# A change to a kernel

A Trainium2 kernel in raw Bass. Each change is traced through the code before it is run; then its result is given, and at the end why.

## The inputs

From the reference program:

~~~python
D_MODEL = 1024
BATCH = 1
SEQ = 128
DEPTH = 2
DEC_BATCH = 1
DEC_SEQ = 512
PAST_LEN = 128
GRID_W = 64
H_A = 6
DA = 32
V_A = 2 * DA
W_B = 256
CONV_W = 3
H_C = 6
NOPE_C = 64
ROPE_C = 32
QK_C = NOPE_C + ROPE_C
V_C = 64
Q_RANK = 192
KV_RANK = 128
IN_COLS = 2 * H_A * 2 * DA + H_A * V_A + 3 * W_B + Q_RANK + KV_RANK + ROPE_C
MIX_W = H_A * V_A + W_B + H_C * V_C
D_FF = 2816
N_EXPERTS = 8
TOP_K = 2
MOE_FF = 1024
N_DENSE = (DEPTH + 1) // 2
N_MOE = DEPTH // 2
ROPE_THETA = 10000.0
Q_BLOCK = 128
EPS = 1e-6
F32 = jnp.float32
kernel_name = 'hybrid_diffattn_shortconv_mla_denoise_step'
~~~

The reference program's inputs, by name, type and shape:

~~~text
x_prompt: float32 [1, 128, 1024]
x_sample: float32 [1, 512, 1024]
cache_diff_k: float32 [1, 2, 128, 6, 2, 32]
cache_diff_v: float32 [1, 2, 128, 6, 64]
cache_mla_ckv: float32 [1, 2, 128, 128]
cache_mla_krope: float32 [1, 2, 128, 32]
c: float32 [1, 1024]
c_ctx: float32 [1024]
w_ada: float32 [2, 1024, 6144]
b_ada: float32 [2, 6144]
norm_mix: float32 [2, 1024]
norm_ffn: float32 [2, 1024]
w_in: float32 [2, 1024, 2272]
qnorm_a: float32 [2, 32]
knorm_a: float32 [2, 32]
lambda_q1: float32 [2, 32]
lambda_k1: float32 [2, 32]
lambda_q2: float32 [2, 32]
lambda_k2: float32 [2, 32]
subln_a: float32 [2, 64]
conv_w: float32 [2, 3, 256]
conv_b: float32 [2, 256]
norm_qa: float32 [2, 192]
w_qb: float32 [2, 192, 576]
norm_kva: float32 [2, 128]
w_kb: float32 [2, 128, 384]
w_vb: float32 [2, 128, 384]
qnorm_c: float32 [2, 96]
knorm_c: float32 [2, 96]
w_out: float32 [2, 1024, 1024]
ffn_w_gate: float32 [1, 1024, 2816]
ffn_w_up: float32 [1, 1024, 2816]
ffn_w_down: float32 [1, 2816, 1024]
router_w: float32 [1, 1024, 8]
moe_w_gate: float32 [1, 8, 1024, 1024]
moe_w_up: float32 [1, 8, 1024, 1024]
moe_w_down: float32 [1, 8, 1024, 1024]
~~~

## The kernel

This version passes the check below. Parts that the changes do not touch are left out, as marked.

~~~python
import math
from contextlib import ExitStack
import numpy as np
import concourse.bass as bass
from concourse import mybir
P = 128
D_MODEL, KC = 1024, 8
CTX, LAT = 128, 512
TOK = CTX + LAT
NT = TOK // P
HALF = TOK // 2
DEPTH = 2
HEADS = 6
DA, VA_W = 32, 64
NOPE, ROPE_W = 64, 32
QK = NOPE + ROPE_W
Q_RANK, KV_RANK = 192, 128
QR = Q_RANK // 2
A_W = HEADS * 2 * DA
W_B = 256
C_W = Q_RANK + KV_RANK + ROPE_W
# ... lines 22 to 26 left out
EPS = 1e-6
KEYS = 5 * P
KT_TILES = 6
# ... lines 30 to 42 left out
R_MIX, R_FFN, R_BADA, R_CW, R_CB, R_QA, N_ROWS = 0, 8, 16, 64, 70, 72, 74
G_QA, G_KA, G_SUB, G_KV, G_QC, G_KC, G_W = 0, 32, 64, 128, 256, 352, 448
M_SHIFT1, M_SCALE1, M_GATE1, M_SHIFT2, M_SCALE2, M_GATE2 = 0, 8, 16, 24, 32, 40
NORMS = 31
# ... lines 47 to 54 left out
class Chain:
    def __init__(self, engine, sem):
        self.engine, self.sem, self.n, self.offset = engine, sem, 0, 0
    def then(self, instruction):
        self.n += 1
        instruction.then_inc(self.sem, 1)
        self.engine.wait_ge(self.sem, self.n + self.offset)
# ... lines 62 to 67 left out
def trunk_program(nc, I, O):
# ... lines 69 to 72 left out
    with ctx:
        def at(name, shape, offset, dt=f32):
            return nc.alloc_sbuf_tensor_at(name, shape, dt, offset=nc_base + offset)
        OFF_X, OFF_RAW, OFF_SPLIT, OFF_H = 0, 20480, 53248, 86016
        OFF_R = OFF_H + 40960
        OFF_QC, OFF_E, OFF_OB = OFF_R + 35328, OFF_R + 46848, OFF_R + 62208
        OFF_U = OFF_R + 67328
        OFF_CN = OFF_U + 3200
# ... lines 81 to 87 left out
        KCn = at("KCn", [P, KT_TILES, HEADS, QK], OFF_H + 18432)
# ... lines 89 to 92 left out
        QA = at("QA", [P, NT, A_W], OFF_R)
        KA = at("KA", [P, KT_TILES, A_W], OFF_R + 7680)
        VA = at("VA", [P, KT_TILES, 2, A_W], OFF_R + 16896, f32r)
        rope_a = at("rope_a", [P, A_W], OFF_R + 16896)
        QC = at("QC", [P, NT, HEADS, QK], OFF_QC)
# ... lines 98 to 105 left out
        rstdT = at("rstdT", [P, TOK], OFF_U)
        sqn = at("sqn", [P, HEADS * QK], OFF_U)
        CC = at("CC", [P, KV_RANK + ROPE_W], OFF_U + 2560)
        HM = at("HM", [P, 2, TOK], OFF_U + 5120)
        CN = at("CN", [P, NT, C_W], OFF_CN)
# ... lines 111 to 133 left out
        def small(name, width, dt=f32):
            t = at(name, [P, width], s_off[0], dt)
            s_off[0] += -(-width * 4 // 32) * 32
            return t
        ident, ones = small("ident", P), small("ones", P)
        MOD = small("MOD", DEPTH * 48 * 2)[:, :].rearrange("p (l m v) -> p l m v", l=DEPTH, v=2)
        GS = small("GS", DEPTH * 2 * KC * 2)[:, :].rearrange("p (l n k v) -> p l n k v", l=DEPTH, n=2, v=2)
        VEC = small("VEC", DEPTH * N_ROWS)[:, :].rearrange("p (l r) -> p l r", l=DEPTH)
        ROPE = small("ROPE", 4 * 64)[:, :].rearrange("p (t s d) -> p t s d", t=4, s=2)
# ... lines 143 to 151 stand in the diff
        names = ("const_ready small_loaded x_loaded x_turned x_stored vec_turned vec_stored silu_c "
# ... lines 153 to 159 stand in the diff
                 "subln_done mix_turned mix_hi mix_lo conv_hi conv_lo act_ready act_hi act_lo "
                 "router_loaded router_hi router_lo logits_ready top_ready top_exp comb_ready comb_turned comb_stored "
                 "y_turned y_storedA y_storedB dve act pool iota_ready").split()
        S = {n: ctx.enter_context(nc.semaphore(n)) for n in names}
# ... lines 164 to 170 left out
            return 16 * (n // RAW_SLOTS + 1) + extra
        def layer_rounds(l):
# ... lines 173 to 178 stand in the diff
        @block.sync
        def _(sp):
            def free_slot(n, value=None):
# ... lines 182 to 186 left out
                else:
                    sp.wait_ge(S["split_lo"], m - N_ADA + 1 + (0 if value is None else value))
# ... lines 189 to 270 left out
        def _(pool):
            ch = Chain(pool, S["pool"])
            nc.gpsimd.memset(ones[:, :], 1.0).then_inc(S["const_ready"], 1)
            nc.gpsimd.memset(VR[:, :, :], 0.0).then_inc(S["const_ready"], 1)
# ... lines 275 to 281 stand in the diff
            for l in range(DEPTH):
                for col, name, n in ((G_QA, "qnorm_a", DA), (G_KA, "knorm_a", DA), (G_SUB, "subln_a", VA_W),
                                     (G_KV, "norm_kva", KV_RANK), (G_QC, "qnorm_c", QK), (G_KC, "knorm_c", QK)):
                    pool.dma_start(GR[:, l, col:col + n], I[name][l:l + 1, :].broadcast_to([P, n])).then_inc(
                        S["lam_in"], 16)
                for i, name in enumerate(("lambda_q1", "lambda_k1", "lambda_q2", "lambda_k2")):
                    pool.dma_start(LB[:, l, i, :], I[name][l:l + 1, :].broadcast_to([P, DA])).then_inc(
# ... lines 289 to 291 left out
            def gain_rope(l, buf, t, groups, d, col, scratch, rotate):
# ... lines 293 to 295 left out
                if not rotate:
                    ins.then_inc(S["roped"], 1)
# ... lines 298 to 303 left out
                for s in range(2):
                    ins = nc.gpsimd.tensor_tensor(
                        out[:, :, :, s, :], pairs[:, :, :, 1 - s, :],
                        sin[:, :, s, :].unsqueeze(1).broadcast_to([P, groups, 2, 8]), ALU.mult)
                ch.then(ins)
                ch.then(nc.gpsimd.tensor_tensor(tail, tail, cos.unsqueeze(1).broadcast_to([P, groups, ROPE_W]),
# ... lines 310 to 333 stand in the diff
                    if g == 1 and t == 0:
                        pool.wait_ge(S["roped"], l * 21 + NT + 1)
                        pool.dma_start(O["new_diff_k"][0, l].rearrange("s h c d -> s (h c d)"),
                                       KA[:, 0, :]).then_inc(S["stores"], 16)
                        stores += 16
                pool.wait_ge(S["roped"], l * 21 + 2 * NT)
                pool.wait_ge(S["cache_loaded"], (l + 1) * 64)
                for t in range(KT_TILES):
                    if t < NT:
                        pool.wait_ge(S["proj_free"], l * 20 + 2 * NT + t + 1)
                    if t == 0:
                        pool.dma_start(O["new_diff_v"][0, l].rearrange("s h e -> s (h e)"),
                                       VN[:, 0, :]).then_inc(S["stores"], 16)
                        stores += 16
                    ch.then(nc.gpsimd.tensor_copy(VA[:, t, 0, :], VN[:, t, :]))
# ... lines 349 to 377 stand in the diff
                dst = O["y_prompt"][0] if t == 0 else O["y_sample"][0, (t - 1) * P:t * P]
                pool.dma_start(dst, xn[:, t, :]).then_inc(S["stores"], 16)
                stores += 16
            pool.wait_ge(S["stores"], stores)
        N_ROW_LOADS = 10 * DEPTH + 1
        def unit_width(l, k):
            if U_QKV <= k < U_LATENT:
                return 4 * (A_W if k < U_QKV + 6 else C_W)
# ... lines 386 to 392 stand in the diff
            split_hi(base + 3)
            split_hi(base + 4)
            act.wait_ge(set_free[0], products_before(base, 0) + 2)
            if l:
                act.wait_ge(S["stores"], l * 64)
            act.dma_start(KA[:, 5, :], I["cache_diff_k"][0, l].rearrange("s h c d -> s (h c d)")).then_inc(
# ... lines 399 to 401 left out
            act.dma_start(CC[:, 0:KV_RANK], I["cache_mla_ckv"][0, l]).then_inc(S["cache_loaded"], 16)
            act.dma_start(CC[:, KV_RANK:], I["cache_mla_krope"][0, l]).then_inc(S["cache_loaded"], 16)
            for g in range(4):
                split_hi(base + U_QKV + 2 * g + 2)
                for t in range(NT):
# ... lines 407 to 411 left out
                    dst, w = ((QA[:, t, :], A_W), (KA[:, t, :], A_W), (VN[:, t, :], A_W), (CN[:, t, :], C_W))[g]
                    A.copy(dst, PS[:, m % 8, 0:w]).then_inc(S["proj_free"], 1)
                    if g < 2:
# ... lines 415 to 428 stand in the diff
            act.wait_ge(S["v_split"], 6 * (l + 1))
            def turned_hi(t):
                act.wait_ge(S["ct_turned"], l * KT_TILES + t + 1)
                bank = PS[:, t % 2, :]
                if t < NT:
                    for j in range(2):
                        A.activation(CQT[t % 2][:, 0, j, :], bank[0:QR, j * P:(j + 1) * P], ACT.Identity,
                                     scale=VEC[0:QR, l, R_QA + j:R_QA + j + 1])
                A.copy(CKT[t % 2][:, 0, :], bank[:, 2 * P:3 * P]).then_inc(S["ct_hi"], 1)
            turned_hi(0)
            for t in range(KT_TILES):
# ... lines 440 to 448 left out
                A.copy(VC[:, t, 0, :], PS[:, 5, 0:A_W]).then_inc(S["lat_k"], 1)
                if t < NT:
                    act.wait_ge(S["lat_q"], l * NT + t + 1)
                    squares(QC[:, t, :, :], HEADS * QK, HEADS).then_inc(S["nsq_ready"], 1)
                    nsq[0] += 1
# ... lines 454 to 459 stand in the diff
            def head_items(comps, head, item0, score0):
                def exps(ti):
                    par = (head + ti) % 2
                    cols = KEYS if TILE_ORDER[ti] else P
                    for c in range(comps):
                        slot = c if comps == 2 else par
                        act.wait_ge(S["max_ready"], score0 + comps * ti + c + 1)
# ... lines 467 to 471 left out
                        A.activation(out, src, ACT.Exp, bias=NM[:, 2 * par + c:2 * par + c + 1],
                                     accum_out=SM[:, 2 * par + c:2 * par + c + 1]).then_inc(S["exp_ready"], 1)
                exps(0)
                for ti in range(NT):
                    if ti + 1 < NT:
# ... lines 477 to 483 stand in the diff
                    h = i * 2 + s
                    item0 = h * NT + l * 60
                    for buf, stack, rows in ((QA, QS[s], (0, 2)), (KA, KS, (0, 1))):
                        src = buf[:, :, bass.ds(h * 2 * DA, 2 * DA)].rearrange("p t (c d) -> p t c d", c=2)
# ... lines 488 to 490 left out
                    for g in (0, 2, 4):
# ... lines 492 to 495 left out
                        A.copy(dst[:, first:first + n], PS[:, 0, 0:n]).then_inc(S["turnA"], 1)
                    head_items(2, s, item0, h * 10 + l * 90)
            with act.Fori(0, HEADS // 2) as i:
                for s in range(2):
                    h = i * 2 + s
                    item0 = h * NT + l * 60 + 30
                    act.wait_ge(S["o_ready"], item0)
                    A.copy(CS[:, 0:NT, :], QC[:, :, bass.ds(h, 1), :].rearrange("p t a d -> p t (a d)")).then_inc(
                        S["lstack_q"], 1)
                    for g in range(3):
                        act.wait_ge(S["lturned"], h * 3 + l * 18 + g + 1)
                        n = min(512, 11 * P - 512 * g)
                        A.copy(LT[s][:, 0, 512 * g:512 * g + n], PS[0:QK, g % 2, 0:n]).then_inc(S["lt_hi"], 1)
                    head_items(1, s, item0, h * NT + l * 90 + 60)
            act.wait_ge(S["o_stored"], (l + 1) * 60)
            split_hi(base + U_OUT)
            A.copy(MIX[:, 0, 3:5, :], CONV[:, :, :]).then_inc(S["conv_hi"], 1)
# ... lines 513 to 518 stand in the diff
                A.copy(MIX[:, 0, 5 * i:5 * i + 3, t * P:(t + 1) * P],
                       PS[:, i, 0:3 * P].rearrange("p (c n) -> p c n", c=3)).then_inc(S["mix_hi"], 1)
            for k in range(1, 6):
                split_hi(base + U_OUT + k)
            if l == 1:
# ... lines 524 to 526 left out
                A.copy(RWS[:, 0, :], RW[:, :]).then_inc(S["router_hi"], 1)
        def ffn_act(A, act, l, base, split_hi):
            rounds, tail = layer_rounds(l)
            acts0 = 0 if l == 0 else 4 * DENSE_ROUNDS + TAIL_PAIRS
            def round_(r, u0, pairs, extra, ahead):
                d_pairs, d_u = extra
                for k in range(2 * pairs + 4):
                    if k < 2 * pairs:
# ... lines 535 to 540 left out
                        else:
# ... lines 542 to 547 left out
                            A.copy(ACTB[:, 0, 2 * j:2 * j + 2, :], AT[:, :, :]).then_inc(S["act_hi"], 1)
# ... lines 549 to 559 left out
        def _(act):
            A = nc.scalar
            def split_hi(u, r=None):
# ... lines 563 to 569 left out
                if k == U_LATENT:
                    qw = 2 * HEADS * QK
                    A.copy(WL[0:QR, 0, 0:qw], src[0:QR, 0:qw])
                    A.copy(WL[:, 0, qw:SMALL_W], src[:, qw:SMALL_W]).then_inc(S["split_hi"], 1)
                    return
                w = unit_width(int(u >= LAYER_U[1]), k)
                A.copy(split[u % 2][:, 0, 0:w], src[:, 0:w]).then_inc(S["split_hi"], 1)
            act.wait_ge(S["vec_stored"], 1)
            A.activation(CSIL, CSIL, ACT.Silu).then_inc(S["silu_c"], 1)
            act.wait_ge(S["lam_summed"], 1)
            A.activation(LTMP[:, :], LTMP[:, :], ACT.Exp).then_inc(S["lam_exp"], 1)
            act.wait_ge(S["setup_done"], 1)
            split_hi(0)
            split_hi(1)
            nsq = [0]
            def squares(src, n, g=None, accum=None):
                if nsq[0]:
                    act.wait_ge(S["nsq_used"], nsq[0])
# ... lines 588 to 593 stand in the diff
                    q = 2 * l + norm
                    if q == 0:
# ... lines 596 to 600 left out
                            act.wait_ge(set_free[s], products_before(last, s))
                    for kc in range(KC):
# ... lines 603 to 608 stand in the diff
                        act.wait_ge(S["hm_ready"], q * KC + kc + 1)
                        for v, a, b in V_RANGES:
                            sh = MOD[:, l, (M_SHIFT1, M_SHIFT2)[norm] + kc, v:v + 1]
# ... lines 612 to 618 stand in the diff
                            A.activation(GT[:, :, 1:2], GT[:, :, 0:1], ACT.Exp).then_inc(S["top_exp"], 1)
                        ffn_act(A, act, l, base, split_hi)
# ... lines 621 to 645 stand in the diff
                bank = PS[:, t % 2, :]
                if t < NT:
# ... lines 648 to 654 left out
            for t in range(KT_TILES):
                if t + 1 < KT_TILES:
                    turned_lo(t + 1)
# ... lines 658 to 667 stand in the diff
                    for c in range(comps):
                        slot = c if comps == 2 else par
                        dve.wait_ge(S["scored"], score0 + comps * ti + c + 1)
# ... lines 671 to 677 left out
                for ti in range(NT):
# ... lines 679 to 682 left out
                    dve.wait_ge(S["exp_ready"], score0 + comps * (ti + 1))
                    ch.then(V.reciprocal(RC[:, 2 * par:2 * par + comps], SM[:, 2 * par:2 * par + comps]))
                    if comps == 2:
                        ch.then(V.tensor_scalar(CNEG[:, par:par + 1], RC[:, 2 * par + 1:2 * par + 2],
                                                SM[:, 2 * par:2 * par + 1], LAM[:, l:l + 1], ALU.mult, ALU.mult))
                        V.scalar_tensor_tensor(out=E[:, par, 0, 0:cols], in0=E[:, par, 1, 0:cols],
                                               scalar=CNEG[:, par:par + 1], in1=E[:, par, 0, 0:cols],
                                               op0=ALU.mult, op1=ALU.add).then_inc(S["w_ready"], 1)
                    dve.wait_ge(S["pt_hi"], item0 + ti + 1)
                    V.tensor_tensor(PTL[:, 0:cols], PSF[:, 3072:3072 + cols], PTH[:, 0:cols].bitcast(f32),
                                    ALU.subtract).then_inc(S["pt_lo"], 1)
                    dve.wait_ge(S["o_ready"], item0 + ti + 1)
                    V.tensor_scalar(store(TILE_ORDER[ti]), PS[:, par, 0:VA_W],
                                    RC[:, 2 * par:2 * par + 1], None, ALU.mult).then_inc(S["o_stored"], 1)
            dve.wait_ge(S["roped"], (l + 1) * 21)
            dve.wait_ge(S["cache_loaded"], (l + 1) * 64)
            with dve.Fori(0, HEADS // 2) as i:
                start = ch.begin(i * 20)
                for s in range(2):
# ... lines 702 to 709 left out
                    for g in (1, 3, 5):
# ... lines 711 to 713 left out
                        V.tensor_copy(dst[:, first:first + 512], PS[:, 1, :]).then_inc(S["turnB"], 1)
# ... lines 715 to 717 left out
            with dve.Fori(0, HEADS // 2) as i:
                start = ch.begin(i * 10)
                for s in range(2):
                    h = i * 2 + s
                    dve.wait_ge(S["o_ready"], h * NT + l * 60 + 30)
                    V.tensor_copy(CS[:, NT:, :], KCn[:, :, bass.ds(h, 1), :].rearrange("p t a d -> p t (a d)")).then_inc(
# ... lines 724 to 732 left out
                ch.end(start, 10, HEADS // 2)
            dve.wait_ge(S["o_stored"], (l + 1) * 60)
            split_lo(base + U_OUT)
# ... lines 736 to 745 stand in the diff
                V.tensor_tensor(MIX[:, 1, 5 * i:5 * i + 3, t * P:(t + 1) * P],
                                PS[:, i, 0:3 * P].rearrange("p (c n) -> p c n", c=3),
                                MIX[:, 0, 5 * i:5 * i + 3, t * P:(t + 1) * P].bitcast(f32), ALU.subtract).then_inc(
                    S["mix_lo"], 1)
            split_lo(base + U_OUT + 1)
        def router_dve(V, dve, ch):
            dve.wait_ge(S["router_hi"], 1)
            V.tensor_tensor(RWS[:, 1, :], RW[:, :], RWS[:, 0, :].bitcast(f32), ALU.subtract).then_inc(S["router_lo"], 1)
            dve.wait_ge(S["logits_ready"], 1)
            ch.then(V.tensor_copy(LG[:, :, :].rearrange("p t e -> p (t e)"), PS[:, 2, 0:NT * EXPERTS]))
            for t in range(NT):
                ch.then(V.max(TOP[:, t, :], LG[:, t, :]))
                ch.then(V.max_index(IDX[:, t, :], TOP[:, t, :], LG[:, t, :]))
# ... lines 759 to 769 left out
            V.tensor_tensor(CB[:, 0, :, :], CB[:, 0, :, :], CB[:, 1, :, :], ALU.add).then_inc(S["comb_ready"], 1)
# ... lines 771 to 774 left out
        def ffn_dve(V, dve, ch, l, base, split_lo, gated_add):
            rounds, tail = layer_rounds(l)
            acts0 = 0 if l == 0 else 4 * DENSE_ROUNDS + TAIL_PAIRS
            def round_(r, e, u0, pairs, extra, ahead):
                d_pairs, d_u = extra
                n_units = 2 * pairs + 4
                for k in range(n_units):
                    if k < 2 * pairs:
                        j = k // 2
                        if k % 2:
# ... lines 785 to 788 left out
                            V.tensor_tensor(at_, sg, PS[:, 4:8, 0:HALF], ALU.mult).then_inc(set_free[1], 1)
                            dve.wait_ge(set_free[1], sets(u0 + k, r, 1) + 1)
                            if l == 1:
                                w = COMB[:, e:e + 1, :] if r is None else COMB[:, bass.ds(e, 1), :]
                                V.tensor_tensor(AT[:, :, :], AT[:, :, :], w.broadcast_to([P, 2, TOK]),
                                                ALU.mult).then_inc(S["act_ready"], 1)
# ... lines 795 to 812 left out
        def _(dve):
            V = nc.vector
            ch = Chain(dve, S["dve"])
            def split_lo(u, r=None):
                n = N_ADA + u
                dve.wait_ge(S["split_hi"], u + 1 + (0 if r is None else r * ROUND))
                k = u - LAYER_U[1] if u >= LAYER_U[1] else u
                src = raw[n % RAW_SLOTS]
                if k == U_LATENT:
                    qw = 2 * HEADS * QK
                    V.tensor_tensor(WL[0:QR, 1, 0:qw], src[0:QR, 0:qw], WL[0:QR, 0, 0:qw].bitcast(f32), ALU.subtract)
                    V.tensor_tensor(WL[:, 1, qw:SMALL_W], src[:, qw:SMALL_W], WL[:, 0, qw:SMALL_W].bitcast(f32),
                                    ALU.subtract).then_inc(S["split_lo"], 1)
                    return
                w = unit_width(int(u >= LAYER_U[1]), k)
                V.tensor_tensor(split[u % 2][:, 1, 0:w], src[:, 0:w], split[u % 2][:, 0, 0:w].bitcast(f32),
                                ALU.subtract).then_inc(S["split_lo"], 1)
# ... lines 830 to 853 left out
            for l in range(DEPTH):
                dve.wait_ge(S["ada_used"], (l + 1) * ADA_UNITS)
                bias = VEC[:, l, R_BADA:R_BADA + 48].unsqueeze(2).broadcast_to([P, 48, 2])
                ch.then(V.tensor_tensor(MOD[:, l, :, :], PS[:, 3 + l, 0:96].rearrange("p (m v) -> p m v", v=2),
                                        bias, ALU.add))
                for norm, m in ((0, M_SCALE1), (1, M_SCALE2)):
# ... lines 860 to 864 left out
                    else:
                        ch.then(ins)
            dve.wait_ge(S["mod_ready"], 1)
# ... lines 868 to 886 stand in the diff
                        for v, a, b in HALVES[hf]:
                            k = chunks + c
                            x = xT[:, k, hf * HALF + a:hf * HALF + b]
                            ins = V.scalar_tensor_tensor(out=x, in0=PS[:, 4 * (u % 2) + 2 * c + hf, a:b],
                                                         scalar=MOD[:, l, gate + k, v:v + 1], in1=x,
                                                         op0=ALU.mult, op1=ALU.add)
                ins.then_inc(set_free[u % 2], 1)
            for l in range(DEPTH):
# ... lines 895 to 904 stand in the diff
                                dve.wait_ge(S["h_lo"], q * KC + kc - 1)
                            for v, a, b in V_RANGES:
# ... lines 907 to 920 left out
                    if norm == 0:
# ... lines 922 to 925 left out
                        V.tensor_tensor(uu, uu, PS[:, 4:8, 0:HALF], ALU.mult).then_inc(set_free[1], 1)
                        dve.wait_ge(set_free[1], products_before(base, 1) + 1)
                        split_lo(base + 3)
                        for c in range(2):
# ... lines 930 to 932 left out
                            for a, b, w in ((0, CTX, CTX), (CTX, TOK, GRID_W)):
# ... lines 934 to 937 left out
                                ch.then(V.scalar_tensor_tensor(out=dst[:, :, 0:w - 1], in0=src[:, :, 1:w],
                                                               scalar=tap[2], in1=dst[:, :, 0:w - 1], op0=ALU.mult,
                                                               op1=ALU.add))
                        dve.wait_ge(S["unit_used"], base + 3)
# ... lines 942 to 948 stand in the diff
                            gated_add(l, M_GATE1, u, 2 * j)
                            split_lo(u + 2)
# ... lines 951 to 957 left out
        def mixer_pe(T, pe, l, base, turn, product):
# ... lines 959 to 964 left out
            for g in range(4):
                w_ = A_W if g < 3 else C_W
                for half in range(2):
                    u = base + U_QKV + 2 * g + half
                    pe.wait_ge(S["split_lo"], u + 1)
# ... lines 970 to 983 left out
            def turn_c(t):
                if t >= 2:
                    pe.wait_ge(S["ct_lo"], l * KT_TILES + t - 1)
                if t < NT:
                    pe.wait_ge(S["nsq_used"], l * NORMS + 2 * NT + t + 1)
                    for j in range(2):
                        turn(PS[0:QR, t % 2, j * P:(j + 1) * P], CN[:, t, j * QR:(j + 1) * QR])
                    kv = CN[:, t, Q_RANK:Q_RANK + KV_RANK]
                else:
                    pe.wait_ge(S["cache_loaded"], (l + 1) * 64)
                    kv = CC[:, 0:KV_RANK]
                turn(PS[:, t % 2, 2 * P:3 * P], kv).then_inc(S["ct_turned"], 1)
            pe.wait_ge(S["split_lo"], base + U_LATENT + 1)
# ... lines 997 to 1021 left out
            def head_items(comps, head, item0, score0, scores, V, v_at):
                def score(ti):
                    par = (head + ti) % 2
                    t = TILE_ORDER[ti]
                    for c in range(comps):
                        slot = c if comps == 2 else par
                        if comps * ti + c >= 2:
                            pe.wait_ge(S["exp_ready"], score0 + comps * ti + c - 1)
# ... lines 1030 to 1033 left out
                for ti in range(NT):
# ... lines 1035 to 1037 left out
                    if comps == 2:
                        pe.wait_ge(S["w_ready"], item0 - l * 30 + ti + 1)
                    else:
                        pe.wait_ge(S["exp_ready"], score0 + ti + 1)
# ... lines 1042 to 1045 left out
                    pe.wait_ge(S["pt_lo"], item0 + ti + 1)
                    if ti >= 2:
                        pe.wait_ge(S["o_stored"], item0 + ti - 1)
                    for j in range(n):
                        tile_ = 1 + j if t else 0
                        for pt, s_ in ((PTH, 0), (PTH, 1), (PTL, 0)):
                            ins = T.matmul(PS[:, par, 0:VA_W], pt[:, j * P:(j + 1) * P],
# ... lines 1053 to 1067 stand in the diff
                                       stack[:, j % tiles, j // tiles, :, :].rearrange("p a d -> p (a d)"))
                        ins.then_inc(S["turned"], 1)
                    pe.wait_ge(S["turnA"], h * 3 + l * 18 + 3)
                    pe.wait_ge(S["turnB"], h * 3 + l * 18 + 3)
# ... lines 1072 to 1077 left out
            with pe.Fori(0, HEADS // 2) as i:
                for s in range(2):
# ... lines 1080 to 1088 stand in the diff
                    pe.wait_ge(S["lt_lo"], h * 3 + l * 18 + 3)
                    def scores(c, t, hf, out, s=s):
                        first = TOK + (P + hf * HALF if t else 0)
# ... lines 1092 to 1098 left out
            pe.wait_ge(S["o_stored"], (l + 1) * 60)
# ... lines 1100 to 1152 left out
        def _(pe):
# ... lines 1154 to 1156 left out
            def product(u, k_chunks, A, r=None, cols=256):
                pe.wait_ge(S["split_lo"], u + 1 + (0 if r is None else r * ROUND))
# ... lines 1159 to 1177 left out
            pe.wait_ge(S["small_loaded"], 16 * (2 + 6 * DEPTH))
# ... lines 1179 to 1195 left out
            for l in range(DEPTH):
                base = LAYER_U[l]
                for norm in range(2):
                    q = 2 * l + norm
                    for kc in range(KC):
# ... lines 1201 to 1204 left out
                        ins.then_inc(S["sq_used"], 1)
# ... lines 1206 to 1242 left out
    arrays, I, O = {}, {}, {}
# ... lines 1244 to 1246 left out
        I[name] = nc.dram_tensor("in_" + name, a.shape, mybir.dt.from_np(a.dtype), kind="ExternalInput").ap()
# ... lines 1248 to 1250 left out
    for name, shape in _OUTPUTS:
# ... lines 1252 to 1255 left out
~~~

## The check

Each version is built for the chip and then run in the instruction-level simulator with its race detector on. The run must end, and the outputs must be finite and agree with the reference within bounds. A version can fail by a data race, a semaphore race, a deadlock, NaN or inf, wrong values, a read of memory that it has not written, or a refusal by the build. The simulator fills memory that was never written with NaN and refuses most reads of bytes that still belong to an earlier tile.

## Change 1, to the kernel above

~~~diff
--- before.py
+++ after.py
@@ -143,9 +143,9 @@
         GR = small("GR", DEPTH * G_W)[:, :].rearrange("p (l g) -> p l g", l=DEPTH)
         CSIL = small("CSIL", 2 * KC)[:, :].rearrange("p (v k) -> p k v", v=2)
         LAM, LTMP = small("LAM", DEPTH), small("LTMP", DEPTH * 2)
-        SS, SSC = small("SS", 12), small("SSC", 2)
+        SS, SSC = small("SS", 24), small("SSC", 4)
         NM, SM, RC, CNEG = small("NM", 4), small("SM", 4), small("RC", 4), small("CNEG", 2)
-        iota8, minus_half = small("iota8", 8), small("minus_half", 1)
+        iota8, eps = small("iota8", 8), small("eps", 1)
         assert nc_base + s_off[0] <= nc.sbuf_usable_end, (nc_base + s_off[0], nc.sbuf_usable_end)
         PS = ctx.enter_context(nc.psum_tensor("PS", [P, 8, 512], f32))
         PSF = PS[:, :, :].rearrange("p b n -> p (b n)")
@@ -153,7 +153,7 @@
                  "ada_used mod_ready lam_in lam_summed lam_exp setup_done "
                  "split_hi split_lo unit_used sq_ready sq_used hm_ready h_hi h_lo "
                  "setA_free setB_free proj_ready proj_free "
-                 "nsq_ready nsq_used means_ready rms_ready x_means x_rstd normed roped v_split cache_loaded stores "
+                 "nsq_ready nsq_used root_ready x_root eps_ready normed roped v_split cache_loaded stores "
                  "ct_turned ct_hi ct_lo lat_ready lat_q lat_k v_lo subln_gained "
                  "stack_hi stack_lo turned turnA turnB scored max_ready exp_ready w_ready pt_ready "
                  "pt_hi pt_lo o_ready o_stored lstack_q lstack_k lturned lt_hi lt_lo "
@@ -173,6 +173,7 @@
             return (DENSE_ROUNDS, TAIL_PAIRS) if l == 0 else (EXPERTS, 0)
         V_RANGES = [(0, 0, CTX), (1, CTX, TOK)]
         HALVES = [[(0, 0, CTX), (1, CTX, HALF)], [(1, 0, HALF)]]
+        root_at = [l * NORMS + m + 1 for l in range(DEPTH) for m in range(NORMS) if not 2 * NT <= m < 3 * NT]
         def sets(u, r, parity):
             n = products_before(u, parity)
             return n if r is None else r * (ROUND // 2) + n
@@ -275,7 +276,7 @@
             ch.then(nc.gpsimd.memset(ident[:, :], 0.0))
             nc.gpsimd.affine_select(out=ident[:, :], in_=ident[:, :], compare_op=ALU.not_equal, fill=1.0, base=0,
                                     pattern=[[-1, P]], channel_multiplier=1).then_inc(S["const_ready"], 1)
-            nc.gpsimd.memset(minus_half[:, :], -0.5).then_inc(S["iota_ready"], 1)
+            nc.gpsimd.memset(eps[:, :], EPS).then_inc(S["eps_ready"], 1)
             for e in range(8):
                 nc.gpsimd.memset(iota8[:, e:e + 1], float(e)).then_inc(S["iota_ready"], 1)
             n_rows = 0
@@ -310,24 +311,12 @@
                                                 ALU.mult))
                 nc.gpsimd.tensor_tensor(tail, tail, scratch, ALU.add).then_inc(S["roped"], 1)
             pool.wait_ge(S["setup_done"], 1)
-            pool.wait_ge(S["iota_ready"], 9)
+            pool.wait_ge(S["iota_ready"], 8)
             stores = 0
-            def x_power(q):
-                pool.wait_ge(S["x_means"], q + 1)
-                nc.gpsimd.tensor_tensor(rstdT[:, :], rstdT[:, :], minus_half[:, 0:1].broadcast_to([P, TOK]),
-                                        ALU.pow).then_inc(S["x_rstd"], 1)
             for l in range(DEPTH):
-                def power(m, sums):
-                    pool.wait_ge(S["means_ready"], l * NORMS + m + 1)
-                    nc.gpsimd.tensor_tensor(sums, sums, minus_half[:, 0:1].broadcast_to([P, sums.shape[1]]),
-                                            ALU.pow).then_inc(S["rms_ready"], 1)
-                x_power(2 * l)
-                power(0, SS[:, 0:2 * HEADS])
                 for m in range(2 * NT):
                     g, t = m // NT, m % NT
                     buf = QA if g == 0 else KA
-                    if m + 1 < 2 * NT:
-                        power(m + 1, SS[:, 0:2 * HEADS])
                     pool.wait_ge(S["normed"], l * 21 + m + 1)
                     gain_rope(l, buf[:, t, :].rearrange("p (g d) -> p g d", d=DA), t, 2 * HEADS, DA,
                               (G_QA, G_KA)[g], rope_a[:, :].rearrange("p (g d) -> p g d", d=DA), t > 0)
@@ -349,29 +338,20 @@
                     nc.gpsimd.tensor_tensor(VA[:, t, 1, :], VN[:, t, :], VA[:, t, 0, :].bitcast(f32),
                                             ALU.subtract).then_inc(S["v_split"], 1)
                 pool.wait_ge(S["stores"], stores)
-                for t in range(NT):
-                    power(2 * NT + t, SSC[:, :])
                 pool.wait_ge(S["nsq_used"], l * NORMS + 2 * NT + 1)
                 pool.dma_start(O["new_mla_ckv"][0, l], CN[:, 0, Q_RANK:Q_RANK + KV_RANK]).then_inc(S["stores"], 16)
                 pool.dma_start(O["new_mla_krope"][0, l], CN[:, 0, Q_RANK + KV_RANK:C_W]).then_inc(S["stores"], 16)
                 stores += 32
                 tiles = [(i % 2, i // 2) for i in range(2 * NT)] + [(1, NT)]
-                power(3 * NT, SS[:, 0:HEADS])
                 for i, (k, t) in enumerate(tiles):
-                    if i + 1 < len(tiles):
-                        power(3 * NT + i + 1, SS[:, 0:HEADS])
                     pool.wait_ge(S["normed"], l * 21 + 2 * NT + i + 1)
                     gain_rope(l, KCn[:, t, :, :] if k else QC[:, t, :, :], t, HEADS, QK, G_KC if k else G_QC,
                               rope_c[:, :, :], 0 < t < 5)
-                power(NORMS - NT, SS[:, 0:HEADS])
                 for t in range(NT):
-                    if t + 1 < NT:
-                        power(NORMS - NT + t + 1, SS[:, 0:HEADS])
                     pool.wait_ge(S["subln_done"], l * NT + t + 1)
                     v = QA[:, t, :].rearrange("p (h e) -> p h e", e=VA_W)
                     gain = GR[:, l, G_SUB:G_SUB + VA_W].unsqueeze(1).broadcast_to([P, HEADS, VA_W])
                     nc.gpsimd.tensor_tensor(v, v, gain, ALU.mult).then_inc(S["subln_gained"], 1)
-                x_power(2 * l + 1)
             for t in range(NT):
                 pool.wait_ge(S["y_storedA"], t + 1)
                 pool.wait_ge(S["y_storedB"], t + 1)
@@ -386,7 +366,7 @@
             if l == 0 and k >= U_FFN + DENSE_ROUNDS * ROUND + 2 * TAIL_PAIRS:
                 return TAIL_FF // P * 256
             return UNIT
-        def mixer_act(A, act, l, base, split_hi, squares, nsq):
+        def mixer_act(A, act, l, base, split_hi, squares, nsq, root):
             act.wait_ge(S["unit_used"], base + 1)
             A.copy(UU[:, :, :].rearrange("p c (h n) -> p (c h) n", h=2), PS[:, 0:4, 0:HALF]).then_inc(S["setA_free"], 1)
             split_hi(base + 2)
@@ -415,14 +395,23 @@
                         act.wait_ge(S["proj_free"], l * 20 + m + 1)
                         squares(dst, A_W).then_inc(S["nsq_ready"], 1)
                         nsq[0] += 1
+                        if t:
+                            root(2 * HEADS, DA)
+                if g < 2:
+                    root(2 * HEADS, DA)
                 if g < 3:
                     split_hi(base + U_QKV + 2 * g + 3)
             act.wait_ge(S["proj_free"], l * 20 + 20)
             for t in range(NT):
-                squares(CN[:, t, 0:Q_RANK], Q_RANK, accum=SSC[:, 0:1]).then_inc(S["act"], 1)
-                act.wait_ge(S["act"], l * NT + t + 1)
+                ssq = SSC[:, 2 * (t % 2):2 * (t % 2) + 2]
+                squares(CN[:, t, 0:Q_RANK], Q_RANK, accum=ssq[:, 0:1]).then_inc(S["act"], 1)
+                act.wait_ge(S["act"], 2 * (l * NT + t) + 1)
                 A.activation(sqn[:, 0:KV_RANK], CN[:, t, Q_RANK:Q_RANK + KV_RANK], ACT.Square,
-                             accum_out=SSC[:, 1:2]).then_inc(S["nsq_ready"], 1)
+                             accum_out=ssq[:, 1:2]).then_inc(S["act"], 1)
+                act.wait_ge(S["act"], 2 * (l * NT + t) + 2)
+                A.activation(ssq[:, 0:1], ssq[:, 0:1], ACT.Sqrt, bias=eps[:, :], scale=1.0 / Q_RANK)
+                A.activation(ssq[:, 1:2], ssq[:, 1:2], ACT.Sqrt, bias=eps[:, :], scale=1.0 / KV_RANK).then_inc(
+                    S["nsq_ready"], 1)
                 nsq[0] += 1
             act.wait_ge(S["unit_used"], base + U_LATENT)
             act.wait_ge(S["stores"], l * 64 + 32)
@@ -454,6 +443,9 @@
                 act.wait_ge(S["lat_k"], l * KT_TILES + t + 1)
                 squares(KCn[:, t, :, :], HEADS * QK, HEADS).then_inc(S["nsq_ready"], 1)
                 nsq[0] += 1
+                if t < NT:
+                    root(HEADS, QK)
+                root(HEADS, QK)
             act.wait_ge(S["roped"], (l + 1) * 21)
             act.wait_ge(S["cache_loaded"], (l + 1) * 64)
             act.wait_ge(S["stores"], (l + 1) * 64)
@@ -477,7 +469,8 @@
                         exps(ti + 1)
                     cols = KEYS if TILE_ORDER[ti] else P
                     act.wait_ge(S["pt_ready"], item0 + ti + 1)
-                    act.wait_ge(S["o_ready"], item0 + ti)
+                    if ti:
+                        act.wait_ge(S["o_ready"], item0 + ti)
                     A.copy(PTH[:, 0:cols], PSF[:, 3072:3072 + cols]).then_inc(S["pt_hi"], 1)
             with act.Fori(0, HEADS // 2) as i:
                 for s in range(2):
@@ -513,6 +506,9 @@
             for t in range(NT):
                 squares(QA[:, t, :], A_W).then_inc(S["nsq_ready"], 1)
                 nsq[0] += 1
+                if t:
+                    root(HEADS, VA_W)
+            root(HEADS, VA_W)
             for w in range(2 * NT):
                 t, i = w // 2, w % 2
                 act.wait_ge(S["mix_turned"], l * 10 + w + 1)
@@ -588,6 +584,13 @@
                 ins = A.activation(sqn[:, 0:n] if g is None else sqn[:, 0:n].rearrange("p (g d) -> p g d", g=g), src,
                                    ACT.Square, **({} if accum is None else {"accum_out": accum}))
                 return ins
+            nroot = [0]
+            def root(g, d):
+                m = nroot[0] % 2
+                act.wait_ge(S["nsq_used"], root_at[nroot[0]])
+                sums = SS[:, 12 * m:12 * m + g]
+                A.activation(sums, sums, ACT.Sqrt, bias=eps[:, :], scale=1.0 / d).then_inc(S["root_ready"], 1)
+                nroot[0] += 1
             for l in range(DEPTH):
                 base = LAYER_U[l]
                 for norm in range(2):
@@ -603,6 +606,9 @@
                         if kc >= 2:
                             act.wait_ge(S["sq_used"], q * KC + kc - 1)
                         A.activation(HM[:, kc % 2, :], xT[:, kc, :], ACT.Square).then_inc(S["sq_ready"], 1)
+                    act.wait_ge(S["sq_used"], (q + 1) * KC)
+                    A.activation(rstdT[:, :].rearrange("p (h n) -> p h n", h=2), PS[:, 0:2, 0:HALF], ACT.Sqrt,
+                                 bias=eps[:, :], scale=1.0 / D_MODEL).then_inc(S["x_root"], 1)
                     if q == 0:
                         act.wait_ge(S["mod_ready"], 1)
                     for kc in range(KC):
@@ -612,7 +618,7 @@
                             ins = A.activation(H[:, 0, kc, a:b], HM[:, kc % 2, a:b], ACT.Identity, bias=sh)
                         ins.then_inc(S["h_hi"], 1)
                     if norm == 0:
-                        mixer_act(A, act, l, base, split_hi, squares, nsq)
+                        mixer_act(A, act, l, base, split_hi, squares, nsq, root)
                     else:
                         if l == 1:
                             act.wait_ge(S["top_ready"], 1)
@@ -621,25 +627,27 @@
             for t in range(NT):
                 act.wait_ge(S["y_turned"], 2 * t + 1)
                 A.copy(xn[:, t, 0:512], PS[:, 0, :]).then_inc(S["y_storedA"], 1)
-        def mixer_dve(V, dve, ch, l, base, split_lo, group_norm, row_norm, nsq):
+        def mixer_dve(V, dve, ch, l, base, split_lo, sums, finish, nsq):
             for g in range(4):
                 split_lo(base + U_QKV + 2 * g + 2)
                 if g < 2:
-                    for t in range(NT):
-                        x = (QA, KA)[g][:, t, :].rearrange("p (g d) -> p g d", d=DA)
-                        group_norm(x, 2 * HEADS, DA, (S["normed"], l * 21 + g * NT + t) if g + t else None).then_inc(S["normed"], 1)
+                    for t in range(NT + 1):
+                        n = l * 21 + g * NT
+                        if t < NT:
+                            sums(2 * HEADS, DA, (S["normed"], n + t - 1) if g * NT + t > 1 else None)
+                        if t:
+                            finish((QA, KA)[g][:, t - 1, :].rearrange("p (g d) -> p g d", d=DA)).then_inc(
+                                S["normed"], 1)
                 if g < 3:
                     split_lo(base + U_QKV + 2 * g + 3)
             for t in range(NT):
                 dve.wait_ge(S["nsq_ready"], nsq[0] + 1)
                 nsq[0] += 1
-                V.tensor_scalar(SSC[:, 0:1], SSC[:, 0:1], 1.0 / Q_RANK, EPS, ALU.mult, ALU.add)
-                V.tensor_scalar(SSC[:, 1:2], SSC[:, 1:2], 1.0 / KV_RANK, EPS, ALU.mult, ALU.add).then_inc(
-                    S["means_ready"], 1)
-                dve.wait_ge(S["rms_ready"], nsq[0])
-                V.tensor_scalar(CN[:, t, 0:Q_RANK], CN[:, t, 0:Q_RANK], SSC[:, 0:1], None, ALU.mult)
+                r = SSC[:, 2 * (t % 2):2 * (t % 2) + 2]
+                ch.then(V.reciprocal(r, r))
+                V.tensor_scalar(CN[:, t, 0:Q_RANK], CN[:, t, 0:Q_RANK], r[:, 0:1], None, ALU.mult)
                 kv = CN[:, t, Q_RANK:Q_RANK + KV_RANK]
-                V.scalar_tensor_tensor(out=kv, in0=kv, scalar=SSC[:, 1:2], in1=GR[:, l, G_KV:G_KV + KV_RANK],
+                V.scalar_tensor_tensor(out=kv, in0=kv, scalar=r[:, 1:2], in1=GR[:, l, G_KV:G_KV + KV_RANK],
                                        op0=ALU.mult, op1=ALU.mult).then_inc(S["nsq_used"], 1)
             def turned_lo(t):
                 dve.wait_ge(S["ct_hi"], l * KT_TILES + t + 1)
@@ -658,10 +666,13 @@
                 dve.wait_ge(S["lat_k"], l * KT_TILES + t + 1)
                 V.tensor_tensor(VC[:, t, 1, :], PS[:, 5, 0:A_W], VC[:, t, 0, :].bitcast(f32), ALU.subtract).then_inc(
                     S["v_lo"], 1)
+                n = l * 21 + 2 * NT + 2 * t
                 if t < NT:
-                    group_norm(QC[:, t, :, :], HEADS, QK, (S["normed"], l * 21 + 2 * NT + 2 * t)).then_inc(S["normed"], 1)
-                group_norm(KCn[:, t, :, :], HEADS, QK,
-                           (S["normed"], l * 21 + 2 * NT + min(2 * t + 1, 2 * NT))).then_inc(S["normed"], 1)
+                    sums(HEADS, QK, (S["normed"], n))
+                sums(HEADS, QK, (S["normed"], n))
+                if t < NT:
+                    finish(QC[:, t, :, :]).then_inc(S["normed"], 1)
+                finish(KCn[:, t, :, :]).then_inc(S["normed"], 1)
             def head_items(comps, head, item0, score0, store):
                 def maxima(ti):
                     par = (head + ti) % 2
@@ -736,10 +747,11 @@
             dve.wait_ge(S["conv_hi"], l + 1)
             V.tensor_tensor(MIX[:, 1, 3:5, :], CONV[:, :, :], MIX[:, 0, 3:5, :].bitcast(f32), ALU.subtract).then_inc(
                 S["conv_lo"], 1)
-            for t in range(NT):
-                group_norm(QA[:, t, :].rearrange("p (h e) -> p h e", e=VA_W), HEADS, VA_W,
-                           (S["subln_done"], l * NT + t) if t else (S["normed"], (l + 1) * 21)).then_inc(
-                    S["subln_done"], 1)
+            for t in range(NT + 1):
+                if t < NT:
+                    sums(HEADS, VA_W, (S["subln_done"], l * NT + t - 1) if t > 1 else (S["normed"], (l + 1) * 21))
+                if t:
+                    finish(QA[:, t - 1, :].rearrange("p (h e) -> p h e", e=VA_W)).then_inc(S["subln_done"], 1)
             for w in range(2 * NT):
                 t, i = w // 2, w % 2
                 dve.wait_ge(S["mix_hi"], l * 10 + w + 1)
@@ -868,19 +880,24 @@
             split_lo(0)
             split_lo(1)
             nsq = [0]
-            def row_norm(sums, scale_n):
-                V.tensor_scalar(sums, sums, 1.0 / scale_n, EPS, ALU.mult, ALU.add).then_inc(S["means_ready"], 1)
-                dve.wait_ge(S["rms_ready"], nsq[0])
-            def group_norm(x, g, d, former=None):
+            nroot = [0, 0]
+            def sums(g, d, former=None):
                 if former is not None:
                     dve.wait_ge(*former)
                 dve.wait_ge(S["nsq_ready"], nsq[0] + 1)
                 nsq[0] += 1
-                V.tensor_reduce(SS[:, 0:g], sqn[:, 0:g * d].rearrange("p (g d) -> p g d", g=g), op=ALU.add,
+                m = nroot[0] % 2
+                V.tensor_reduce(SS[:, 12 * m:12 * m + g], sqn[:, 0:g * d].rearrange("p (g d) -> p g d", g=g), op=ALU.add,
                                 axis=AX.X).then_inc(S["nsq_used"], 1)
-                dve.wait_ge(S["nsq_used"], nsq[0])
-                row_norm(SS[:, 0:g], d)
-                return V.tensor_tensor(x, x, SS[:, 0:g].unsqueeze(2).broadcast_to([P, g, d]), ALU.mult)
+                nroot[0] += 1
+            def finish(x):
+                g, d = x.shape[1], x.shape[2]
+                m = nroot[1] % 2
+                nroot[1] += 1
+                dve.wait_ge(S["root_ready"], nroot[1])
+                r = SS[:, 12 * m:12 * m + g]
+                ch.then(V.reciprocal(r, r))
+                return V.tensor_tensor(x, x, r.unsqueeze(2).broadcast_to([P, g, d]), ALU.mult)
             def gated_add(l, gate, u, chunks):
                 for c in range(2):
                     for hf in range(2):
@@ -895,10 +912,8 @@
                 base = LAYER_U[l]
                 for norm in range(2):
                     q = 2 * l + norm
-                    dve.wait_ge(S["sq_used"], (q + 1) * KC)
-                    V.tensor_scalar(rstdT[:, :].rearrange("p (h n) -> p h n", h=2), PS[:, 0:2, 0:HALF],
-                                    1.0 / D_MODEL, EPS, ALU.mult, ALU.add).then_inc(S["x_means"], 1)
-                    dve.wait_ge(S["x_rstd"], q + 1)
+                    dve.wait_ge(S["x_root"], q + 1)
+                    ch.then(V.reciprocal(rstdT[:, :], rstdT[:, :]))
                     for kc in range(KC + 1):
                         if kc < KC:
                             if kc >= 2:
@@ -942,7 +957,7 @@
                         cv = CONV[:, :, :].rearrange("p c (h n) -> p (c h) n", h=2)
                         V.tensor_tensor(cv, cv, PS[:, 0:4, 0:HALF], ALU.mult).then_inc(set_free[0], 1)
                         split_lo(base + 4)
-                        mixer_dve(V, dve, ch, l, base, split_lo, group_norm, row_norm, nsq)
+                        mixer_dve(V, dve, ch, l, base, split_lo, sums, finish, nsq)
                         for j in range(4):
                             u = base + U_OUT + j
                             dve.wait_ge(S["unit_used"], u + 1)
@@ -1053,15 +1068,15 @@
                                            V[:, tile_, s_, v_at], start=(j == 0 and s_ == 0 and pt is PTH),
                                            stop=(j == n - 1 and pt is PTL))
                     ins.then_inc(S["o_ready"], 1)
+                pe.wait_ge(S["o_stored"], item0 + NT)
             pe.wait_ge(S["v_split"], (l + 1) * 6)
             with pe.Fori(0, HEADS // 2) as i:
                 for s in range(2):
                     h = i * 2 + s
                     pe.wait_ge(S["stack_lo"], h + l * HEADS + 1)
-                    pe.wait_ge(S["o_stored"], h * NT + l * 60)
                     for g in range(6):
-                        count = S[("turnA", "turnB")[g % 2]]
-                        pe.wait_ge(count, h * 3 + l * 18 + g // 2)
+                        if g >= 2:
+                            pe.wait_ge(S[("turnA", "turnB")[g % 2]], h * 3 + l * 18 + g // 2)
                         stack, tiles, first = (QS[s], NT, 4 * g) if g < 3 else (KS, KT_TILES, 4 * (g - 3))
                         for j in range(first, min(first + 4, 2 * tiles)):
                             ins = turn(PS[:, g % 2, (j - first) * P:(j - first + 1) * P],
@@ -1080,9 +1095,9 @@
                     h = i * 2 + s
                     pe.wait_ge(S["lstack_q"], h + l * HEADS + 1)
                     pe.wait_ge(S["lstack_k"], h + l * HEADS + 1)
-                    pe.wait_ge(S["o_stored"], h * NT + l * 60 + 30)
                     for g in range(3):
-                        pe.wait_ge(S["lt_lo"], h * 3 + l * 18 + (1 if g == 2 else 0))
+                        if g == 2:
+                            pe.wait_ge(S["lt_lo"], h * 3 + l * 18 + 1)
                         for j in range(4 * g, min(4 * g + 4, NT + KT_TILES)):
                             ins = turn(PS[0:QK, g % 2, (j - 4 * g) * P:(j - 4 * g + 1) * P], CS[:, j, :])
                         ins.then_inc(S["lturned"], 1)
~~~

### Trace

1. The hunks in order.
 - Small tensors: `SS` 12 to 24 columns, `SSC` 2 to 4, `minus_half` becomes `eps`.
 - Names: `means_ready rms_ready x_means x_rstd` go; `root_ready x_root eps_ready` come.
 - `root_at`: a list of `nsq_used` thresholds.
 - Pool setup: memset of `eps` with `eps_ready`; the `iota_ready` wait goes from 9 to 8.
 - Pool body: every `power` and `x_power` goes.
 - ACT: `root` on `SS` halves, Sqrt on `SSC` pairs, Sqrt of PS banks 0:2 into `rstdT`, and a guard `if ti:` on the `o_ready` wait.
 - DVE: `sums`/`finish` replace `group_norm`; reciprocals on `SS`, `SSC`, `rstdT`.
 - PE: `o_stored` wait moved to the end of a head; `turnA`, `turnB`, `lt_lo` waits thinned.

2. Space. `small` rounds to 32 bytes: `SS` goes from 64 to 96, `SSC` stays 32, `eps` equals `minus_half`. Growth is 32 bytes per partition; the total cannot be formed and the growth is small.

3. `root_at` counts. NT=5, NORMS=31: m in 0..9 and 15..30 gives 26 entries per layer, skipping the five CN norms 10..14. Entry 0 is 1, entry 9 is 10, entry 10 is 16, entry 26 (layer 1) is 32. `root` calls per layer: 5+5, then 2*5+1=11, then 5, total 26. They match.

4. Q/K norms, slots of `SS`. `sums(t)` uses slot nroot%2 and must follow `finish(t-2)`. Its wait is `normed >= n + t - 1`.
 - g=0, t=2: wait 1, which is `finish(0)`.
 - g=1, t=0: n=5, wait 4, `finish` of g=0 t=3; nroot 5 reuses the slot of nroot 3.
 - g=1, t=4: wait 8, `finish` of g=1 t=2.
 - Layer 1, t=0 and 1 have no wait; they reuse the slots of nroot 24 and 25, the last two subln tiles. DVE has since waited `mix_hi`, which ACT increments after `mix_turned`; PE's turns must follow `subln_gained`, which Pool raises after `subln_done`, though the PE wait itself is in left-out lines. The printed links agree; that PE wait is unseen.

5. Could ACT and DVE block each other there? ACT: squares(0), squares(1) after `nsq_used` 1, root(0), squares(2) after `nsq_used` 2, root(1), and so on to root(4) after `nsq_used` 5. DVE: sums(0), sums(1), finish(0) after `root_ready` 1, sums(2), ..., finish(4) after `root_ready` 5. Each wait names an earlier item of the other queue, so no cycle.

6. CN norms. `act` rises twice per tile: waits 2*(5l+t)+1 and +2, that is 1, 2 for the first tile, 9, 10 for t=4, 11 at layer 1. The two Square passes write overlapping `sqn` and are separated by the first wait; the Sqrt pair follows the second. The first Sqrt has no increment, but the Trainium skill's GPSIMD and PSUM notes aside, its ScalarE queue is stated strict FIFO, and the next Sqrt on that engine carries `nsq_ready`. The split halves of `WL` have the same form. `squares` at t=1 waits `nsq_used` 11, after DVE's last read of the pair. Slot reuse closes.

7. Latent norms. At tile t DVE runs sums(Q), sums(K), finish(Q), finish(K), both `sums` after `normed >= 21l+10+2t`. Tile 0 waits 10, tile 3 waits 16, tile 5 waits 20; each covers every earlier finish. ACT runs squares(Q), squares(K) (after `nsq_used` 16), root, root with thresholds 16 and 17. Order matches `finish`. Subln: t=0,1 wait `normed` 21(l+1); t=2 waits `subln_done` 5l+1, `finish(0)`. Closed.

8. `rstdT` shares OFF_U with `sqn` (2560 and 2304 bytes). ACT now writes it. At q=1 the last `sqn` read is the last subln `sums`, and ACT's last `root` waited for that `nsq_used`. At q=2 the former `rstdT` reads precede `hm_ready`, on which ACT waited at q=1. Later writers of banks 0 and 1 need `h_lo`, which DVE raises after `x_root`. In shape, both sides are [P,2,320]; PSUM input, SBUF output and a [P,1] bias pointer are legal for ScalarE.

9. PE waits. Does dropping `o_ready` at ti=0 expose `PTH`? PE ends each head with `pe.wait_ge(S["o_stored"], item0 + NT)`, so its `pt_ready` for the next head follows all five outputs of the former one. Head 5 of the first loop waits 25+5=30, which replaces the dropped `...+ 30` wait. `turnA`/`turnB` for g=0,1: PE has already waited `h*3+l*18+3` in the former head. `lt_lo` g=0,1: the `+ 3` wait does the same. DVE needs only `o_ready` to store, so no deadlock.

10. Who writes `eps`, and what orders that before ACT reads it? The writer is Pool: `nc.gpsimd.memset(eps[:, :], EPS).then_inc(S["eps_ready"], 1)`. The first reader is ACT's Sqrt at q=0 with `bias=eps[:, :]`. The name `eps_ready` is new, so any wait on it would be an added line; the diff holds only the name and the increment. No engine waits on it.

11. Could another chain cover it? ACT's waits before that Sqrt, as far as printed, are `vec_stored`, `lam_summed`, `setup_done`, the split units, and `sq_used` 8.
 - `const_ready` increments come from `ones`, `VR` and the `affine_select`, all issued before the `eps` memset, so they say nothing of it.
 - The `iota_ready` memsets follow `eps` on Pool, but the printed wait for 8 is Pool's own, after `setup_done`. An unseen wait for `iota_ready` 9 elsewhere would now never be met, and one for 8 would not have been exact before with nine increments; so no useful early one is to be expected.
 - The `lam_in` DMAs follow `eps` in Pool's program and lead to `lam_summed`. But a DMA's issue does not show that an earlier compute instruction finished: the code itself waits for its own `roped` before `pool.dma_start(O["new_diff_k"]...)`. The Trainium skill's GPSIMD page says completion gates only what waits on the instruction's semaphore, and that the cores do not hold back the next Pool instruction.
 - Pool's first compute after the `iota_ready` wait is `gain_rope` behind `normed`, which lies downstream of the Sqrt.
 The old code had no such gap: `minus_half` was read by Pool after Pool's own wait for 9. The write and the first read of `eps` are therefore unordered by any printed line.

12. Weight. In time the memset runs very early and the Sqrt much later, so values would likely come out right and NaN is unlikely; the race detector judges order, not timing. The other places closed, apart from the unseen PE wait in step 4. The forecast is a data race on `eps`, between Pool's memset and ACT's Sqrt at layer 0. The remaining doubt is a setup link in the left-out lines, or the detector taking Pool's DMA issue as ordered after the memset.

Verdict before the run: it fails with a data race (chance of passing: 13 in 100).

### Result

The version failed with a data race.

~~~text
RaceCondition: Single-core race (core 0)
READ(eps_126) without proper synchronization with prior op WRITE(eps_126) which is Pool instruction #10, but this READ is only synchronized with Pool instructions through #9.
Prior Instruction I-513 :  PL Memset out=[dt.float32@eps_126_set:[[1, 128], [1, 1]]] mode=Const constant=897988541  update:S[eps_ready]++1
Current Instruction I-981 : ACT Activation wait:S[sq_used]>=8 out=[dt.float32@rstdT_78_set:[[640, 128], [1, 640]]] in=[dt.float32@PS_set:[[4096, 128], [512, 2], [1, 320]], dt.float32@eps_126_set:[[1, 128], [1, 1]], 0.0009765625, 0] func=ActivationFunctionType.Sqrt  update:S[x_root]++1
~~~

## Trying a fix

Steps 10 and 11 found this. READ of `eps_126` is ACT's I-981, the Sqrt behind `sq_used` 8; WRITE is Pool #10, I-513, which raises `eps_ready`. ACT's order reaches only Pool #9. ACT must wait for `eps_ready` 1 before its first Sqrt; one wait covers every later `bias=eps`.

~~~diff
--- before.py
+++ after.py
@@ -585,4 +585,5 @@
                                    ACT.Square, **({} if accum is None else {"accum_out": accum}))
                 return ins
+            act.wait_ge(S["eps_ready"], 1)
             nroot = [0]
             def root(g, d):
~~~

ACT executes the new wait once, before its layer loop, so Pool's memset is ordered before the Sqrt into `rstdT` and all later ones. The memset stands in Pool's setup and waits for nothing from this point of ACT, and `eps_ready` is raised exactly once, so no cycle or miscount arises. The risk is a second fault that this early race hid: slot reuse in `SS` and `SSC`, or the thinned PE waits. The printed counts close there. Chance of passing: 83 in 100.

The patched version passed the check.

The run confirms that ACT's wait orders the memset before the Sqrt, and no second fault showed; the patched version was not run on a chip. The patch cures the fault and gives up no part of the change: ACT waits once, for an increment that Pool raises during setup. The same wait directly before the first Sqrt would serve as well.

## Why change 1 failed

The rule that decides the case is the one on the Trainium skill's architecture page: engines run in parallel and synchronize only through semaphores. In the passing kernel the constant was `minus_half`. Pool wrote it and Pool read it in `x_power` and `power`, after its own `pool.wait_ge(S["iota_ready"], 9)`. The change moved the reader to ACT and brought no wait along.

On a chip too, Pool and ACT run independently. The memset is issued during setup and the Sqrt comes after eight `sq_used` increments, so a stale read is unlikely in time. Harm on a chip was not run and is unclear.

The trace in hindsight. The forecast was right, and by the reported cause. Steps 10 and 11 decided it and hold: no wait on `eps_ready`, and no other chain. The message settles step 12's doubt about a setup link or Pool's DMA issue covering the memset.

The counts recheck: 26 `root_at` entries per layer, waits 4, 8, 10, 16, 20 and 30. Step 4 rested on a left-out PE wait; the patched version passed with those lines as they were, and no race showed on the `SS` slots.

To carry over. When a change hands a constant written by one engine to a reader on another, check that the reader's engine waits, directly or through a chain of waits, for an increment that is ordered after the completion of that write; a new semaphore that is only incremented orders nothing.
